# A change to a kernel

A Trainium2 kernel in raw Bass. Each change is traced through the code before it is run; then its result is given, and at the end why.

## The inputs

From the reference program:

~~~python
D_MODEL = 2048
BATCH = 1
SEQ = 256
DEPTH = 2
CHUNK = 64
N_MIXERS = 2
Q_BLOCK = 128
MLA_HEADS = 16
QK_NOPE = 128
QK_ROPE = 64
V_HEAD = 128
Q_LORA = 512
KV_LORA = 512
ROPE_THETA = 10000.0
MLA_QK = QK_NOPE + QK_ROPE
MLA_WIDTH = MLA_HEADS * V_HEAD
MLA_IN = Q_LORA + KV_LORA + QK_ROPE + MLA_WIDTH
ML_HEADS = 8
ML_QK = 128
ML_V = 256
ML_QK_WIDTH = ML_HEADS * ML_QK
ML_WIDTH = ML_HEADS * ML_V
CONV_W = 4
ML_IN = 2 * ML_QK_WIDTH + 2 * ML_WIDTH + 2 * ML_HEADS + ML_WIDTH
ALPHA = (2 * DEPTH) ** 0.25
BETA = (8 * DEPTH) ** -0.25
EPS = 1e-6
DEPTH_2 = 1
HEAD_DIM = 128
N_HEADS_A = D_MODEL // 256
N_KV_A = max(1, N_HEADS_A // 4)
N_HEADS_B = D_MODEL // 256
GRID_W = 64
NA_ROWS = 8
NA_COLS = 16
ROPE_AXIS_DIM = HEAD_DIM // 2
D_FF = -(-(8 * D_MODEL) // (3 * 256)) * 256
NORM_EPS = 1e-6
D_IN = sum(IN_SPLITS)
_drawn_inputs = setup_inputs
def setup_inputs(seed=0):
    out = dict(first_inputs(seed))
    for name, value in second_inputs(seed + 1).items():
        if name != "x":
            out[name + "_2"] = value
    return out
def setup_inputs(seed=0):
    import zlib
    import numpy as np
    out = dict(_drawn_inputs(seed))
    spreads = {}
    factors = {'mla_q_norm': 8.0,
     'mla_kv_norm': 8.0,
     'ml_conv_b': 8.0,
     'ml_head_norm': 8.0,
     'b_ada_2': 3.21,
     'norm1_w_2': 8.0,
     'q_norm_w_2': 8.0,
     'k_norm_w_2': 8.0,
     'nat_rpb_2': 8.0,
     'norm2_w_2': 3.644}
    for name, (base, spread) in spreads.items():
        noise = np.random.default_rng([zlib.crc32(name.encode()), seed]).standard_normal(out[name].shape)
        drawn = base * np.exp(spread * noise) if base else spread * noise
        out[name] = __import__('jax').numpy.asarray(drawn.astype(out[name].dtype))
    for name, factor in factors.items():
        out[name] = (out[name] * factor).astype(out[name].dtype)
    return out
~~~

## The kernel

This version passes the check below. Parts that the changes do not touch are left out, as marked.

~~~python
from contextlib import ExitStack
import concourse.bass as bass
from concourse import mybir
import numpy as np
ALU = mybir.AluOpType
ACT = mybir.ActivationFunctionType
AX_X = mybir.AxisListType.X
F32 = mybir.dt.float32
F32R = mybir.dt.float32r
I32 = mybir.dt.int32
P = 128
SEQ = 256
TOK = SEQ // P
D = 2048
KD = D // P
COLS = 1024
HALF = 512
# ... lines 18 to 39 left out
for _name, _n in (("ident", 128), ("inv_freq", 32), ("causal", 256), ("window", 64), ("zeros", PAD_ROWS * N_A * REL_R // 32),
# ... lines 41 to 63 left out
TURN_PLAN = (
    "c:dve kr@0:act krt@0:act krT@0:act z1@1:act cT@0:split8 qr@1:act qn0@0:act qn1@1:act qrT@0:dve kn0@1:dve "
    "kn1@0:act v0@1:act v1@0:act z0@1:act mo0@1:dve mo1@0:dve "
    "ada1a@1:act x1Ta@1:split5 mlq@0:taps8 x1Tb:split4 mlk@1:taps8 mv0:act gates:dve mv1@1:act mo_0:act mo_1:act mz0:act mz1@0:act "
    "yTa:split8 lo0:dve yTb:split8 lo1@1:dve "
    "ada1@0:dve hTa@1:split5 qa:act hTb:split4 kva@1:act qb:act kb:act g1@1:act qaT@1:act kaT@1:act vb@0:act "
    "ga0@1:act ga1@1:act gb0@1:act gb1:act oa0:dve ob0:dve oa1:dve ob1:dve mTa:split4 wo0:dve mTb:split4 wo1@1:dve "
    "ada2@0:dve h2Ta:split5 ffn0:product1 h2Tb@1:split4 ffn1@1:product1").split() \
# ... lines 72 to 88 left out
LAST_BLOCK = {"c": B_Z, "z1": B_QR, "qr": B_QN, "qn0": B_QN + 4, "qn1": B_KN, "kn0": B_KN + 4, "kn1": B_V,
              "v0": B_V + 4, "v1": B_Z0, "z0": B_MO, "mo0": B_MO + 16, "mo1": B_CONV, "mlq": B_CONV + 16,
              "mlk": B_VOZ, "lo0": B_LO + 16, "lo1": B_QA, "qa": B_KVA, "kva": B_QB, "qb": B_KB, "kb": B_VB,
# ... lines 92 to 99 left out
BANKS_BEFORE = {_name: 4 * _n for _n, _name in enumerate(
    ("cT", "x1Ta", "x1Tb", "yTa", "yTb", "hTa", "hTb", "mTa", "mTb", "h2Ta", "h2Tb"))}
# ... lines 102 to 105 left out
ADA_BESIDE = {"z1": 16, "kv": 12, "z0": 16, "mo0": 16, "mo1": 14, "mlq": 0, "mlk": 4, "mv0": 16, "mv1": 16, "mo_0": 16,
              "mo_1": 16, "mz0": 6, "mz1": 6, "lo0": 16, "lo1": 14,
# ... lines 108 to 136 left out
def two_block_kernel(nc, positions, x, xT, pack, const, gate_b, qk_norm, rpbT, mla_w_in, mla_w_qb, mla_w_kvb,
# ... lines 138 to 141 left out
    with ExitStack() as ctx:
        def at(name, kb, shape, dt=F32):
            return nc.alloc_sbuf_tensor_at(name, shape, dt, offset=BASE + int(kb * K))
# ... lines 145 to 151 left out
        X = at("X", 80, [P, TOK, D])
        ada_raw = at("ada_raw", 96, [P, RING, HALF])
        acc_g = at("acc_g", 104, [P, D])
        acc_s = at("acc_s", 112, [P, 2, D])
# ... lines 156 to 161 left out
        row_w = at("row_w", 128, [P, D])
        row_b = at("row_b", 136, [P, D])
        c_tok = at("c_tok", 144, [P, TOK, 2 * LORA])
        z_tok = at("z_tok", 152, [P, TOK, D])
# ... lines 166 to 183 left out
        oz = at("oz", 176.5, [P, TOK, D])
# ... lines 185 to 187 left out
        h_norm = at("h_norm", 160, [P, TOK, D])
        qa_tok = at("qa_tok", 128, [P, TOK, N_A, HD])
        yaL = at("yaL", 128, [P, N_A, SEQ], F32R)
        g_row = at("g_row", 136, [P, D])
# ... lines 192 to 209 left out
        g2_row = at("g2_row", 96, [P, D])
        final_row = at("final_row", 56, [P, D])
        tmp = at("tmp", 200, [P, COLS])
        ident = at("ident", 204, [P, P])
# ... lines 214 to 219 left out
        mvar = at("mvar", 206.4375, [P, TOK, 2])
        ss = at("ss", 206.46875, [P, 32])
        ra = at("ra", 206.59375, [P, 32])
        ry = at("ry", 206.71875, [P, 32])
# ... lines 224 to 247 left out
        causal = at("causal", 134, [P, SEQ])
        G_col = at("G_col", 135, [P, TOK, ML_H])
        E_col = at("E_col", 135.0625, [P, TOK, ML_H])
        dens = at("dens", 135.125, [P, 16])
        dinv = at("dinv", 135.1875, [P, 16])
        cos2 = at("cos2", 144, [P, TOK, HD // 2])
        sin2 = at("sin2", 144.5, [P, TOK, HD // 2])
        qkn = at("qkn", 145, [P, 2, HD])
# ... lines 256 to 261 stand in the diff
        block_done = sem("block_done")
        tiles_turned = sem("tiles_turned")
        turn_done = sem("turn_done")
        tile_split = sem("tile_split")
        taps_done = sem("taps_done")
        product_done = sem("product_done")
        freed_sem = {"act": sem("act_freed"), "dve": sem("dve_freed"), "split": tile_split, "taps": taps_done,
                     "product": product_done}
# ... lines 270 to 275 left out
        def ev(name):
            if name not in events:
                events[name] = sem("e_" + name)
            return events[name]
# ... lines 280 to 292 left out
        M2 = {n: sem(f"ml_{n}") for n in ("prep", "prepc", "st", "bc", "arg", "exp", "w", "pv", "h", "sq", "y",
                                          "hi")}
        def col(name, k):
            o = PACK[name][0] + k
            return pk[:, o:o + 1]
        def complete(name):
            if name in BANKS_BEFORE:
                return tiles_turned, BANKS_BEFORE[name] + 4
# ... lines 301 to 306 stand in the diff
        def landed(n, j):
            two = max(0, min(n + 1, B_DOWN) - B_FFN)
            two = (two + RING - 1 - j) // RING if two > 0 else 0
            return 16 * (n // RING + 1 + two)
        def acc_part(u):
            vec, part = u // 4, (u % 4) * HALF
            if vec in (2, 5):
# ... lines 314 to 320 stand in the diff
        x_starts = (0, 2, 4, 8, 12, KD)
        X_PARTS = len(x_starts) - 1
        def x_part(q):
            return slice(x_starts[q], x_starts[q + 1])
        def gate_up(g):
            return ps[:, g:g + 4 * HALF].rearrange("p (t c n) -> p t c n", t=TOK, c=2)
        block = ctx.enter_context(nc.Block())
        @block.sync
        def _(sp):
# ... lines 330 to 391 left out
            def input_beside(b):
                if b == 1:
                    sp.wait_ge(A1["summed"], MLA_H)
                if 1 <= b < 5:
                    tok, h = divmod(b - 1, 2)
                    load("x", X[:, tok, h * COLS:(h + 1) * COLS], x[0, tok * P:(tok + 1) * P, h * COLS:(h + 1) * COLS])
            blocks(B_MO + 16, 16, mla_w_out[0], COLS, input_beside)
            def first_rows(b):
                if b == 4:
                    sp.wait_ge(block_done, B_CONV)
                if 4 <= b < 8:
                    half_row("rows0", (row_w, row_b)[(b - 4) // 2], (ln_w, ln_b)[(b - 4) // 2], 0, b % 2)
# ... lines 404 to 411 left out
            def second_constants(b):
                if b == 14:
                    sp.wait_ge(tile_split, SPLIT_BASE["yTb"] + 8)
                if b in (14, 17):
                    half_row("rows1", row_w, ln_w, 1, (b - 14) // 3)
                if b in (20, 23):
                    half_row("rows1", row_b, ln_b, 1, (b - 20) // 3)
# ... lines 419 to 455 left out
            for q in range(2):
                sp.wait_ge(ev(f"result{2 * q}"), 1)
                sp.dma_start(out[0, 0:P, q * COLS:(q + 1) * COLS], X[:, 0, q * COLS:(q + 1) * COLS]) \
                  .then_inc(ev("stored"), 16)
            for c in range(2):
                for q in range(2):
                    cols_ = slice(q * COLS + c * HALF, q * COLS + (c + 1) * HALF)
                    sp.wait_ge(ev(f"result{q}"), 2 + c - q)
                    sp.dma_start(out[0, P:2 * P, cols_], X[:, 1, cols_]).then_inc(ev("stored"), 16)
            sp.wait_ge(ev("stored"), 96)
        @block.gpsimd
        def _(pool):
# ... lines 468 to 497 left out
            load("ident", ident[:, :], cst("ident"))
            load("pos", pos_i[:, :], positions)
            load("inv_freq", inv_freq[:, :], cst("inv_freq"))
            init_acc(0, acc_s[:, :, :].rearrange(flat), 0, 2 * D, 8)
# ... lines 502 to 513 left out
            init_acc(1, acc_g[:, :], 2 * D, D, 12)
# ... lines 515 to 527 left out
            pool.wait_ge(*complete("ada1"))
            pool.wait_ge(tile_split, SPLIT_BASE["hTa"] + 5)
            init_acc(2, acc_s[:, :, :].rearrange(flat), 3 * D, 2 * D, 20)
# ... lines 531 to 542 left out
            pool.wait_ge(ev("x_squares"), 9)
# ... lines 544 to 546 left out
        def _(act):
            own = [0]
            def link(ins):
                own[0] += 1
                ins.then_inc(s_act, 1)
                act.wait_ge(s_act, own[0])
            def hi_block(n, j, count):
# ... lines 554 to 556 left out
                nc.scalar.copy(hi[:, j, :], raw[:, j, :]).then_inc(hi_ready, 1)
# ... lines 558 to 596 left out
            def operand_part(names, part, event, gain, shift):
                name = names[part]
                g = grp(name)
# ... lines 600 to 610 left out
            def half_squares(q, event, scratch, toks=range(TOK)):
                for tok in toks:
                    act.wait_ge(ev(event), 2 * q + tok + 1)
                    nc.scalar.activation(scratch(tok, q), X[:, tok, q * COLS:(q + 1) * COLS], ACT.Square,
                                         accum_out=ss[:, 2 * q + tok:2 * q + tok + 1]).then_inc(ev("x_squares"), 1)
            def rms_tile(n, squares):
                act.wait_ge(ev("x_squares"), squares)
                act.wait_ge(ev("rms"), n)
                for q in range(2):
                    c = slice(q * COLS, (q + 1) * COLS)
                    nc.scalar.mul(h_norm[:, 0, c], X[:, 0, c], ry[:, 0:1]).then_inc(ev("h_norm0"), 1)
            def x_hi(q):
                act.wait_ge(ev(f"xT{q}"), 16)
                nc.scalar.copy(XH[:, x_part(q), :], xT_raw[:, x_part(q), :]).then_inc(ev("x_hi"), 1)
            x_hi(0)
            act.wait_ge(ev("w0_half"), 16)
            nc.scalar.copy(hi[:, 0, 0:HALF], raw[:, 0, 0:HALF]).then_inc(ev("hi0_half"), 1)
            act.wait_ge(w_landed[0], 16)
            nc.scalar.copy(hi[:, 0, HALF:COLS], raw[:, 0, HALF:COLS]).then_inc(hi_ready, 1)
# ... lines 630 to 633 left out
            def inputs_before(b):
                if b % RING == 0:
                    x_hi(b // RING + 1)
                if b == 15:
                    act.wait_ge(ev("small1"), 16)
                    nc.scalar.copy(small_parts[:, :, 0, :], small_raw[:, :, :]).then_inc(ev("small_hi"), 1)
# ... lines 640 to 647 left out
            for i in range(4):
                if i >= 2:
                    act.wait_ge(ev("c_squares"), i - 1)
                nc.scalar.activation(tmp[:, (i % 2) * HALF:(i % 2 + 1) * HALF], ps[:, g + i * HALF:g + (i + 1) * HALF],
                                     ACT.Square, accum_out=ss[:, i:i + 1]).then_inc(ev("c_squares"), 1)
            def key_rope_before(b):
                if b == 9:
                    act.wait_ge(*complete("kr"))
                    nc.scalar.copy(krf[:, :], ps[:, grp("kr"):grp("kr") + SEQ]).then_inc(freed_sem["act"], 1)
# ... lines 657 to 660 left out
            for r in range(2):
                rows_ = slice(r * ROPE, (r + 1) * ROPE)
                ins = nc.scalar.copy(krT[rows_, r, :], ps[rows_, g:g + SEQ])
# ... lines 664 to 666 left out
            g = grp("cT")
# ... lines 668 to 688 left out
            def mla_exp(h):
# ... lines 690 to 692 left out
                for blk, (o, nk) in enumerate(MLA_UNITS):
                    u = 2 * h + blk
                    ins = nc.scalar.activation(prob[:, h % 2, o:o + nk], ps[:, mla_score + o:mla_score + o + nk],
                                               ACT.Exp, bias=nmax[:, u:u + 1], accum_out=rsum[:, u:u + 1])
                ins.then_inc(A1["exped"], 1)
            def mla_copy(h):
# ... lines 699 to 701 left out
                nc.scalar.copy(probT[:, :], ps[:, mla_turned:mla_turned + 3 * P]).then_inc(A1["copied"], 1)
            def mla_hi(h):
                act.wait_ge(A1["backed"], h + 1)
                nc.scalar.copy(YH[:, mla_head(h), :], ps[:, mla_back:mla_back + SEQ]).then_inc(A1["hi"], 1)
# ... lines 706 to 708 left out
            for k in range(24):
# ... lines 710 to 713 left out
                if k == 7:
                    act.wait_ge(ev("z0_half"), 1)
                    nc.scalar.copy(z_tok[:, 0, 0:COLS], T("z0", 0)).then_inc(ev("z0_freed0"), 1)
                if k == 8:
                    act.wait_ge(*complete("z0"))
                    nc.scalar.copy(z_tok[:, 1, 0:COLS], T("z0", 1)).then_inc(freed_sem["act"], 1)
# ... lines 720 to 732 left out
            def norm_first(half):
                xs = X[:, 0, half * COLS:(half + 1) * COLS]
                nc.scalar.activation(xs, xs, ACT.Identity, scale=ry[:, 0:1], bias=shift_col[:, 0:1]) \
# ... lines 736 to 738 left out
            turn("ada1a")
            nc.scalar.copy(mods[:, 0, :], columns("ada1a", 0)).then_inc(freed_sem["act"], 1)
# ... lines 741 to 746 left out
            def conv_before(q):
                g = grp(("mlq", "mlk")[q])
# ... lines 749 to 762 left out
            nc.scalar.copy(small_parts[:, :, 0, :], small_raw[:, :, :]).then_inc(ev("small_hi"), 1)
# ... lines 764 to 785 left out
            def heads_before(b):
# ... lines 787 to 790 left out
                if b >= 9 and (b - 9) % 4 == 0:
                    h = (b - 9) // 4
                    for tok in range(TOK):
# ... lines 794 to 797 left out
                        nc.scalar.activation(tmp[:, (u % 4) * ML_V:(u % 4 + 1) * ML_V], h_tok[:, h, tok, :], ACT.Square,
                                             accum_out=ss[:, u:u + 1]).then_inc(M2["sq"], 1)
# ... lines 800 to 804 left out
            for name, k0, b0, b1 in (("yTa", 0, 3, 8), ("yTb", 8, 8, 16)):
                for k in range(0 if k0 else 2, 8):
                    if k % 2 == 0:
                        bank_turned(name, k // 2)
                    o = grp(name) + k * SEQ
                    nc.scalar.mul(XH[:, k0 + k, :], ps[:, o:o + SEQ], col("head_norm", k0 + k)).then_inc(M2["hi"], 1)
                    if k0 == 0 and k == 3:
                        heads_before(37)
                rest_blocks(B_LO, b0, b1)
# ... lines 814 to 825 stand in the diff
            rms_tile(1, 1)
            act.wait_ge(ev("rms"), 2)
            nc.scalar.mul(h_norm[:, 1, COLS:], X[:, 1, COLS:], ry[:, 1:2]).then_inc(ev("h_norm1_rest"), 1)
            act.wait_ge(freed_sem["dve"], FREED["ada1"][1])
            modulated = (lambda k: A_col[:, k:k + 1], lambda k: mods[:, 0, k:k + 1])
            operand_part(("hTa", "hTb"), 0, "h_full", *modulated)
            rest_blocks(B_QA, 4, 8)
            operand_part(("hTa", "hTb"), 1, "h_full", *modulated)
            rest_blocks(B_QA, 8, 16)
            first4(B_KVA)
            each_tok("qa", lambda t: qa_tok[:, t].rearrange(flat))
# ... lines 837 to 856 left out
            def blk_step(i):
                if i < 32:
# ... lines 859 to 862 left out
                    nc.scalar.activation(prob2[:, i % 3, :], ps[:, o:o + SEQ], ACT.Exp, bias=nmax2[:, i:i + 1],
                                         accum_out=rsum2[:, i:i + 1]).then_inc(A3["exped"], 1)
                if i >= 3 and i % 2 and i < 34:
# ... lines 866 to 869 left out
                    nc.scalar.copy(probT2[:, :, :].rearrange(flat), ps[:, turn_slot:turn_slot + HALF]) \
                      .then_inc(A3["copied"], 1)
                if i >= 4 and i % 2 == 0:
# ... lines 873 to 875 left out
                    nc.scalar.copy(H[:, hh, :], ps[:, value_slot:value_slot + SEQ]).then_inc(A3["hi"], 1)
# ... lines 877 to 903 left out
            for name in ("mTa", "mTb"):
                g = grp(name)
                for k in range(4):
                    k0 = (8 if name == "mTb" else 0) + 2 * k
                    bank_turned(name, k)
                    nc.scalar.copy(XH[:, k0:k0 + 2, :].rearrange(flat), ps[:, g + k * HALF:g + (k + 1) * HALF]) \
# ... lines 910 to 916 left out
            half_squares(0, "x3", lambda t, q: h_norm[:, t, q * COLS:(q + 1) * COLS])
            rest(B_WO + 16, 16)
            scratch = lambda t, q: h_norm[:, t, q * COLS:(q + 1) * COLS]
# ... lines 920 to 926 left out
            act.wait_ge(freed_sem["dve"], FREED["ada2"][1])
# ... lines 928 to 932 left out
            def ffn_hi(p):
                act.wait_ge(ev("ffn_turned"), p + 1)
                g = grp(f"ffn{p}")
                nc.scalar.copy(FH[:, 4 * p:4 * p + 4, :].rearrange(flat), ps[:, g:g + COLS]) \
# ... lines 937 to 957 left out
            for tok in range(TOK):
                if tok == 0:
                    half_squares(1, "x4", lambda t, q: xsq[:, 2 * t + q, :], (tok,))
                else:
                    for c in range(2):
                        act.wait_ge(ev("x4"), 4 + c)
                        nc.scalar.activation(xsq[:, 3, c * HALF:(c + 1) * HALF],
                                             X[:, 1, COLS + c * HALF:COLS + (c + 1) * HALF], ACT.Square,
                                             accum_out=ss[:, 3 * (c + 1):3 * (c + 1) + 1]).then_inc(ev("x_squares"), 1)
                    act.wait_ge(ev("last_weighted"), 1)
                    nc.scalar.mul(X[:, 0, COLS:], X[:, 0, COLS:], ry[:, 0:1]).then_inc(ev("result2"), 1)
                act.wait_ge(ev("rms"), 5 + tok)
                for c in range(tok + 1):
                    cols_ = slice(c * HALF, (c + 1) * HALF) if tok else slice(0, COLS)
                    nc.scalar.mul(X[:, tok, cols_], X[:, tok, cols_], ry[:, tok:tok + 1]).then_inc(ev("result0"), 1)
        @block.vector
        def _(dve):
# ... lines 975 to 981 left out
            def link(ins):
                after(mark(ins))
            def lo_block(n, j):
                dve.wait_ge(hi_ready, n + 1)
                nc.vector.tensor_tensor(lo[:, j, :], raw[:, j, :], hi[:, j, :].bitcast(F32), ALU.subtract) \
# ... lines 987 to 1022 left out
            def turn(name):
                dve.wait_ge(*complete(name))
                return grp(name)
# ... lines 1026 to 1028 left out
            def rsqrt(n, scale, src, event=None, at=0):
                a, y, t = ra[:, at:at + n], ry[:, at:at + n], rt[:, at:at + n]
                if n == 1:
# ... lines 1032 to 1036 left out
                    link(nc.vector.scalar_tensor_tensor(out=y, in0=t, scalar=3.0, in1=y, op0=ALU.subtract,
                                                        op1=ALU.mult))
                    link(nc.vector.scalar_tensor_tensor(out=t, in0=y, scalar=a, in1=y, op0=ALU.mult, op1=ALU.mult))
                    link(nc.vector.scalar_tensor_tensor(out=t, in0=t, scalar=40.0 / 3.0, in1=t, op0=ALU.subtract,
# ... lines 1041 to 1070 left out
            def residual(name, q, between=skip):
                turn(name)
                for tok in range(TOK):
                    xs = X[:, tok, q * COLS:(q + 1) * COLS]
# ... lines 1075 to 1085 left out
            def last_residual(name, tok):
# ... lines 1087 to 1090 left out
                xs = X[:, tok, COLS:]
# ... lines 1092 to 1103 left out
            def split_operand(part, event, n0, first_lo=False):
                for k, n in ((0, 1), (1, 1), (2, 2), (4, 2), (6, 2)) if part == 0 else ((k, 2) for k in range(8, 16, 2)):
# ... lines 1106 to 1111 left out
                    nc.vector.tensor_tensor(l, src, h.bitcast(F32), ALU.subtract).then_inc(tile_split, 1)
# ... lines 1113 to 1115 left out
            def x_lo(q):
                dve.wait_ge(ev("x_hi"), q + 1)
                nc.vector.tensor_tensor(XL[:, x_part(q), :], xT_raw[:, x_part(q), :],
                                        XH[:, x_part(q), :].bitcast(F32), ALU.subtract).then_inc(ev("x_lo"), 1)
            x_lo(0)
            dve.wait_ge(ev("hi0_half"), 1)
            nc.vector.tensor_tensor(lo[:, 0, 0:HALF], raw[:, 0, 0:HALF], hi[:, 0, 0:HALF].bitcast(F32),
                                    ALU.subtract).then_inc(ev("lo0_half"), 1)
            dve.wait_ge(hi_ready, 1)
            nc.vector.tensor_tensor(lo[:, 0, HALF:COLS], raw[:, 0, HALF:COLS], hi[:, 0, HALF:COLS].bitcast(F32),
                                    ALU.subtract).then_inc(lo_ready, 1)
# ... lines 1127 to 1164 left out
            def key_lo():
                dve.wait_ge(ev("small_hi"), 1)
                nc.vector.tensor_tensor(small_parts[:, :, 1, :], small_raw[:, :, :],
                                        small_parts[:, :, 0, :].bitcast(F32), ALU.subtract).then_inc(ev("small_lo"), 1)
            def fold_table():
                dve.wait_ge(ev("ident"), 16)
# ... lines 1171 to 1267 left out
            def mla_lo(h):
                dve.wait_ge(A1["hi"], h + 1)
                hd = mla_head(h)
                nc.vector.tensor_tensor(YL[:, hd, :], ps[:, mla_back:mla_back + SEQ], YH[:, hd, :].bitcast(F32),
                                        ALU.subtract).then_inc(A1["lo"], 1)
# ... lines 1273 to 1308 left out
            def quarter(name, tok, c, event):
                dve.wait_ge(*event)
                for cc in c:
                    xs = X[:, tok, COLS + cc * HALF:COLS + (cc + 1) * HALF]
                    o = grp(name) + (2 * tok + cc) * HALF
                    ins = nc.vector.scalar_tensor_tensor(out=xs, in0=xs, scalar=ALPHA, in1=ps[:, o:o + HALF],
# ... lines 1315 to 1320 left out
                    mark(nc.vector.bn_stats(st[:, tok, 2 + cc, :], xs))
            quarter("mo1", 0, (0, 1), (ev("mo1_half"), 1))
            quarter("mo1", 1, (0,), (ev("mo1_three"), 1))
            def statistics(tok):
                after(own[0])
                link(nc.vector.bn_aggr(mvar[:, tok, :], st[:, tok, :, :]))
                rsqrt(1, 1.0, mvar[:, tok, 1:2], at=tok)
            statistics(0)
            nc.vector.scalar_tensor_tensor(out=shift_col[:, 0:1], in0=mvar[:, 0, 0:1], scalar=-1.0, in1=ry[:, 0:1],
# ... lines 1330 to 1332 left out
            for half in range(2):
                xs = X[:, 1, half * COLS:(half + 1) * COLS]
                nc.vector.tensor_scalar(xs, xs, mvar[:, 1, 0:1], ry[:, 1:2], ALU.subtract, ALU.mult) \
                  .then_inc(ev("normed1"), 1)
            split_operand(0, "x1_full", B_CONV, first_lo=True)
            def x1_rows(i):
                def do():
# ... lines 1340 to 1348 left out
                    nc.vector.tensor_tensor(X[:, tok, :], X[:, tok, :], (row_b if i % 2 else row_w)[:, :],
# ... lines 1350 to 1355 left out
            def conv_before(q):
                g = grp(("mlq", "mlk")[q])
# ... lines 1358 to 1374 left out
            nc.vector.tensor_tensor(small_parts[:, :, 1, 0:40], small_raw[:, :, 0:40],
                                    small_parts[:, :, 0, 0:40].bitcast(F32), ALU.subtract).then_inc(ev("small_lo"), 1)
# ... lines 1377 to 1393 left out
            link(nc.vector.scalar_tensor_tensor(out=gf[:, :], in0=gf[:, :], scalar=0.0, in1=ge[:, :], op0=ALU.min,
                                                op1=ALU.subtract))
            link(nc.vector.tensor_tensor_scan(gF[:, :], gM[:, :], gf[:, :], 0.0, ALU.mult, ALU.add))
            link(nc.vector.tensor_tensor(gi[:, :], gi[:, :], gF[:, :], ALU.subtract))
# ... lines 1398 to 1451 left out
            def norm_factors(u0):
# ... lines 1453 to 1455 left out
                rsqrt(8, 1.0 / ML_V, ss[:, u0:u0 + 8])
            def gated(u0, n):
                dve.wait_ge(ev("z_used"), 1 + u0 // 8)
                for u in range(u0, u0 + n):
                    h, tok = u // 2, u % 2
                    o = oz[:, tok, h * ML_V:(h + 1) * ML_V]
                    nc.vector.scalar_tensor_tensor(out=o, in0=h_tok[:, h, tok, :], scalar=ry[:, u % 8:u % 8 + 1], in1=o,
# ... lines 1463 to 1481 left out
            def split_y(name, k0, ks):
                for k in ks:
                    o = grp(name) + k * SEQ
# ... lines 1485 to 1488 left out
                    nc.vector.scalar_tensor_tensor(out=XL[:, k0 + k, :], in0=ps[:, o:o + SEQ],
                                                   scalar=col("head_norm", k0 + k),
                                                   in1=XH[:, k0 + k, :].bitcast(F32), op0=ALU.mult, op1=ALU.subtract) \
# ... lines 1492 to 1507 left out
            residual("lo0", 0, lambda: rest_blocks(B_LO + 16, 4, 5, 16, "lo1"))
# ... lines 1509 to 1515 left out
            rest_blocks(B_LO + 16, 5, 16, 16, "lo1")
            def rms_token(tok, n_squares, src):
                dve.wait_ge(ev("x_squares"), n_squares)
                if src is None:
                    src = ss[:, 4 + tok:5 + tok]
                    link(nc.vector.tensor_tensor(src, ss[:, tok:tok + 1], ss[:, 2 + tok:3 + tok], ALU.add))
                rsqrt(1, 1.0 / D, src, ev("rms"), at=tok)
            def normalise_second(halves):
                for half in halves:
# ... lines 1525 to 1546 stand in the diff
            split_operand(0, "h_full", B_QA)
            rest_blocks(B_QA, 4, 8, 16)
            split_operand(1, "h_full", B_QA)
            rest_blocks(B_QA, 8, 16, 16, beside=("qa", 4))
            first4(B_KVA)
            rest(B_KVA, 8, "kva")
            first4(B_QB)
            def norm_heads(x, heads, which):
                sq = tmp[:, 0:heads * HD].rearrange("p (h e) -> p h e", e=HD)
                def squares():
                    link(nc.vector.tensor_tensor(sq, x, x, ALU.mult))
                    link(nc.vector.tensor_reduce(ss[:, 0:heads], sq, AX_X, ALU.add))
                def scale():
                    rsqrt(heads, 1.0 / HD, ss[:, 0:heads])
                    link(nc.vector.tensor_tensor(x, x, ry[:, 0:heads].unsqueeze(2).broadcast_to([P, heads, HD]),
# ... lines 1562 to 1567 left out
            def rope_heads(x, heads, tok, event):
# ... lines 1569 to 1581 left out
                def sums():
                    mark(nc.vector.tensor_tensor(x0, t[0], t[1], ALU.subtract))
# ... lines 1584 to 1620 left out
            def blk_maximum(i):
                if i >= 5 and i % 2:
# ... lines 1623 to 1625 left out
                    nc.vector.tensor_tensor(L[:, hh, :], ps[:, value_slot:value_slot + SEQ],
                                            H[:, hh, :].bitcast(F32), ALU.subtract).then_inc(A3["lo"], 1)
# ... lines 1628 to 1661 left out
            def split_merged(name, k):
                g = grp(name)
                k0 = (8 if name == "mTb" else 0) + 2 * k
                dve.wait_ge(ev("m_hi"), k0 // 2 + 1)
                nc.vector.tensor_tensor(XL[:, k0:k0 + 2, :].rearrange(flat), ps[:, g + k * HALF:g + (k + 1) * HALF],
                                        XH[:, k0:k0 + 2, :].rearrange(flat).bitcast(F32), ALU.subtract) \
# ... lines 1668 to 1700 left out
            def gated_token(name, q, tok, row, event):
                xs = X[:, tok, q * COLS:(q + 1) * COLS]
# ... lines 1703 to 1708 left out
                nc.vector.tensor_tensor(xs, xs, tmp[:, :], ALU.add).then_inc(ev(event), 1)
# ... lines 1710 to 1721 left out
            rms_token(0, 5, None)
# ... lines 1723 to 1725 left out
            rms_token(1, 6, None)
            normalise_second((0,))
            modulation("ada2", "norm2", True)
            normalise_second((1,))
            split_operand(0, "h2_full", B_FFN)
            def ffn_product(p):
                up = gate_up(grp(f"ffn{p}"))[:, :, 1, :]
# ... lines 1733 to 1735 left out
            def ffn_lo(p):
                g = grp(f"ffn{p}")
                dve.wait_ge(ev("ffn_hi"), p + 1)
                nc.vector.tensor_tensor(FL[:, 4 * p:4 * p + 4, :].rearrange(flat), ps[:, g:g + COLS],
                                        FH[:, 4 * p:4 * p + 4, :].rearrange(flat).bitcast(F32),
                                        ALU.subtract).then_inc(product_done, 1)
# ... lines 1742 to 1759 left out
            dve.wait_ge(ev("x_squares"), 8)
# ... lines 1761 to 1768 left out
            def last_quarter(c):
                dve.wait_ge(*(complete("down1") if c else (ev("down1_three"), 1)))
                cols_ = slice(COLS + c * HALF, COLS + (c + 1) * HALF)
# ... lines 1772 to 1774 left out
                nc.vector.tensor_tensor(X[:, 1, cols_], X[:, 1, cols_], t, ALU.add).then_inc(ev("x4"), 1)
            last_quarter(0)
            last_quarter(1)
            dve.wait_ge(ev("x_squares"), 10)
            link(nc.vector.tensor_tensor(ss[:, 3:4], ss[:, 3:4], ss[:, 1:2], ALU.add))
            dve.wait_ge(ev("x_squares"), 11)
            link(nc.vector.tensor_tensor(ss[:, 6:7], ss[:, 6:7], ss[:, 3:4], ALU.add))
            rms_token(1, 11, ss[:, 6:7])
            for c in range(2):
                cols_ = slice(COLS + c * HALF, COLS + (c + 1) * HALF)
# ... lines 1785 to 1788 left out
        def _(pe):
            mm = nc.tensor.matmul
            def start(name):
                if LAST_IN_GROUP[name] is not None:
                    kind, n = FREED[LAST_IN_GROUP[name]]
                    pe.wait_ge(freed_sem[kind], n)
                return grp(name)
# ... lines 1796 to 1906 left out
            def unread(o, n):
                for _i in range(n):
                    mm(ps[:, o:o + P], ones[:, :], ones[:, :], start=True, stop=True, skip_group_check=True)
            def first_block(g, b):
                for c in range(2):
                    for w, xs in ((hi, (XH, XL)), (lo, (XH,))):
# ... lines 1913 to 1916 left out
                        for x in xs:
                            pe.wait_ge(ev("x_hi" if x is XH else "x_lo"), 1)
                            for tok in range(TOK):
                                o = g + (2 * tok + c) * HALF
                                ins = mm(ps[:, o:o + HALF], x[:, b, tok * P:(tok + 1) * P],
                                         w[:, b, c * HALF:(c + 1) * HALF], start=(b == 0 and w is hi and x is XH),
                                         stop=False, skip_group_check=True)
                ins.then_inc(block_done, 1)
            pe.wait_ge(ev("ones"), 1)
            unread(grp("z1"), 9)
# ... lines 1927 to 1930 left out
            def key_rope_after(b):
                if b == 4:
                    small_linear("kr", ROPE, 1)
                if b == 7:
# ... lines 1935 to 1937 left out
                    for tok in range(TOK):
                        ins = mm(ps[:, g + 2 * tok * HALF:g + 2 * tok * HALF + ROPE], krf[:, tok * P:(tok + 1) * P],
                                 fold[:, :], start=True, stop=True, skip_group_check=True)
# ... lines 1941 to 1957 left out
            def mla_scores(h):
# ... lines 1959 to 1964 left out
                for blk, (o, nk) in enumerate(MLA_UNITS):
                    t = slice(blk * P, (blk + 1) * P)
                    dst = ps[:, mla_score + o:mla_score + o + nk]
                    mm(dst, qT[:, hd, t], kT[:, hd, 0:nk], start=(blk == 0), stop=False, skip_group_check=True)
                    ins = mm(dst, qrT[:, hd // 2, t], krT[:, hd % 2, 0:nk], start=False, stop=True,
                             skip_group_check=True)
                ins.then_inc(A1["scored"], 1)
            def mla_turns(h):
# ... lines 1973 to 1975 left out
                for n in range(3):
                    ins = nc.tensor.transpose(ps[:, mla_turned + n * P:mla_turned + (n + 1) * P],
                                              prob[:, h % 2, n * P:(n + 1) * P], ident[:, :])
                ins.then_inc(A1["turned"], 1)
            def mla_values(h):
# ... lines 1981 to 1984 left out
                for n, (tok, keys) in enumerate(((0, 0), (1, 0), (1, 1))):
                    o = mla_value + tok * P
                    ins = mm(ps[:, o:o + P], probT[:, n * P:(n + 1) * P], v_tok[:, keys, hd * P:(hd + 1) * P],
                             start=(n == 0), stop=(tok == keys), skip_group_check=True)
                ins.then_inc(A1["summed"], 1)
            def mla_backs(h):
# ... lines 1991 to 1993 left out
                for tok in range(TOK):
                    ins = nc.tensor.transpose(ps[:, mla_back + tok * P:mla_back + (tok + 1) * P],
                                              y_tok[:, (2 * h + tok) % 4, :], ident[:, :])
# ... lines 1997 to 2008 left out
            def z_part(b, tok):
                if tok == 0:
                    pe.wait_ge(lo_ready, B_Z0 + b + 1)
                ins = token_part(grp("z0"), 16, XH, XL, b, tok)
# ... lines 2013 to 2016 left out
            def out_part(b, tok):
# ... lines 2018 to 2024 left out
                ins = token_part(grp("mo0"), 16, YH, YL, b, tok, row=mla_head(b))
# ... lines 2026 to 2046 left out
            def ada_columns(name, vecs, units):
                g = start(name)
                pe.wait_ge(ada_used, 16 * units)
                for n, vec in enumerate(vecs):
                    for k in range(KD):
                        o = g + (KD * n + k) * COPIES[name]
                        ins = mm(ps[:, o:o + COPIES[name]], acc_s[:, vec, k * P:(k + 1) * P],
                                 ones[:, 0:COPIES[name]], start=True, stop=True, skip_group_check=True)
                done(ins)
            ada_columns("ada1a", (0,), 4)
            start("x1Ta")
            x1_ready = [(ev("normed0"), 1), (ev("normed1"), 1)]
            turn_first("x1Ta", X, x1_ready, [(k, t) for k in range(8) for t in range(TOK)])
# ... lines 2060 to 2063 left out
            transposes("x1Tb", operand_tiles(X, 8))
# ... lines 2065 to 2069 left out
            def prepare_heads():
                pe.wait_ge(freed_sem["act"], FREED["mo_1"][1])
                pe.wait_ge(ev("exp_m"), 1)
                for n, src in enumerate((gi, gF)):
                    for tok in range(TOK):
                        o = 6 * HALF + 16 * n + 8 * tok
                        ins = nc.tensor.transpose(ps[:, o:o + 8], src[:, tok * P:(tok + 1) * P], ident[0:8, 0:8])
# ... lines 2077 to 2079 left out
            def head_scores(h):
# ... lines 2081 to 2083 left out
                mm(ps[:, b:b + SEQ], select[:, h, :], ge[:, :], start=True, stop=True,
                   skip_group_check=True).then_inc(M2["bc"], 1)
# ... lines 2086 to 2089 left out
                mm(ps[:, b:b + SEQ], kk[:, 0:P], qq, start=True, stop=True, skip_group_check=True)
                mm(ps[:, b + SEQ:b + SEQ + P], kk[:, P:SEQ], qq[:, P:SEQ], start=True, stop=True,
                   skip_group_check=True).then_inc(M2["st"], 1)
            def head_values(h):
                pe.wait_ge(M2["w"], h + 1)
                d = decay[:, h % 2, :]
                for tok in range(TOK):
# ... lines 2097 to 2102 left out
                    for n, (w, s) in enumerate(parts):
                        ins = mm(ps[:, b:b + ML_V + 1], w, mv[:, s, h, :], start=(n == 0),
                                 stop=(n == len(parts) - 1), skip_group_check=True)
# ... lines 2106 to 2125 left out
            token_major("lo0", B_LO, 16, XH, XL, y_tiles, blocks=(6, 16))
            token_major("lo1", B_LO + 16, 16, XH, XL, half_done=True)
            def ada_row(name, units):
                g = start(name)
                pe.wait_ge(ada_used, 16 * units)
                for n in range(4):
                    ins = mm(ps[:, g + n * HALF:g + (n + 1) * HALF], ones[:, :], acc_g[:, n * HALF:(n + 1) * HALF],
                             start=True, stop=True, skip_group_check=True)
# ... lines 2134 to 2141 stand in the diff
            token_major("qa", B_QA, 16, XH, XL, h_tiles, blocks=(0, 5))
            pe.wait_ge(ev("h_norm0"), 2)
            pe.wait_ge(ev("h_norm1_rest"), 1)
            transposes("hTb", operand_tiles(h_norm, 8))
            token_major("qa", B_QA, 16, XH, XL, h_tiles, blocks=(5, 16))
            token_major("kva", B_KVA, 8, XH, XL, per_block=2)
            feature_major("qb", B_QB, 16, XH, XL)
            feature_major("kb", B_KB, 16, XH, XL)
# ... lines 2150 to 2161 left out
            def blk_step(i):
                if i == 0:
                    pe.wait_ge(freed_sem["act"], FREED["vb"][1])
                if i < 32:
                    h, t = (i % 16) // 2, slice(i % 2 * P, (i % 2 + 1) * P)
# ... lines 2167 to 2170 left out
                    mm(ps[:, o:o + SEQ], q, k, start=True, stop=True, skip_group_check=True).then_inc(A3["scored"], 1)
                if i >= 4 and i % 2 == 0:
# ... lines 2173 to 2177 left out
                    for t in range(TOK):
                        v = vb_tok[:, t, h * HD:(h + 1) * HD] if h < N_A \
                            else kva_tok[:, t, N_KV + (h - N_A) // (N_A // N_KV), :]
                        ins = mm(ps[:, o:o + SEQ], v, probT2[:, t, :], start=(t == 0), stop=(t == TOK - 1),
                                 skip_group_check=True)
                    ins.then_inc(A3["summed"], 1)
                if 2 <= i < 34:
# ... lines 2185 to 2188 left out
                    for t in range(TOK):
                        o = turn_slot + t * SEQ + u % 2 * P
                        ins = nc.tensor.transpose(ps[:, o:o + P], prob2[:, u % 3, t * P:(t + 1) * P], ident[:, :])
                    ins.then_inc(A3["turned"], 1)
            def gate_slot(slot):
                q, r = divmod(slot, 16)
                name, n0 = ("ga0", "ga1", "gb0")[q], B_MERGE + 16 * q
                g = grp(name)
# ... lines 2197 to 2237 left out
            ada_columns("ada2", (0, 1), 20)
            start("h2Ta")
            turn_first("h2Ta", h_norm, h2_ready, [(k, t) for k in range(8) for t in range(TOK)])
            def turn_product(p):
                pe.wait_ge(ev("ffn_product"), p + 1)
                g = grp(f"ffn{p}")
                for f in range(4):
                    for tok in range(TOK):
                        o = g + f * SEQ + tok * P
                        ins = nc.tensor.transpose(ps[:, o:o + P], tmp[:, tok * HALF + f * P:tok * HALF + (f + 1) * P],
                                                  ident[:, :])
# ... lines 2249 to 2255 left out
            transposes("h2Tb", operand_tiles(h_norm, 8))
# ... lines 2257 to 2266 left out
def shape_constants():
# ... lines 2268 to 2271 left out
    put("ident", np.eye(P))
# ... lines 2273 to 2279 left out
    tok = np.arange(SEQ)
# ... lines 2281 to 2286 left out
_OUTS = [((1, SEQ, D), "float32")]
def kernel(**inputs):
# ... lines 2289 to 2297 left out
    args = {
# ... lines 2299 to 2307 left out
        "final_w": i["final_w_2"].reshape(1, D),
# ... lines 2309 to 2321 left out
~~~

## The check

Each version is built for the chip and then run in the instruction-level simulator with its race detector on. The run must end, and the outputs must be finite and agree with the reference within bounds. A version can fail by a data race, a semaphore race, a deadlock, NaN or inf, wrong values, a read of memory that it has not written, or a refusal by the build. The simulator fills memory that was never written with NaN and refuses most reads of bytes that still belong to an earlier tile. The race detector takes semaphore waits and drains, with what follows from them, as order. Queue order serves between TensorE's matmuls and transposes, except in the row-tile case below; on another engine it does not order a compute instruction's write after an earlier compute instruction's read, whatever the distance. It also counts as data races, when nothing orders them, two engines on one PSUM bank and 32-partition quadrant, reads included; two matmuls from different row tiles of one tiling mode into one bank and quadrant; and two Pool instructions in which different Q7 cores both read or both write the same 16 partitions, the cores being counted from each operand's start partition. A wait on an engine's compute instruction covers its earlier compute instructions. Most reads of SBUF or PSUM bytes last written under another tensor's name are refused, padding included.

## Change 1, to the kernel above

~~~diff
--- before.py
+++ after.py
@@ -256,6 +256,7 @@
         window = at("window", 195.25, [P, GRID_W])
         padded = nc.dram_tensor("padded_bias", [2, 2 * GRID_W - 1, N_A * REL_R], F32, kind="Internal").ap()
         rope2 = at("rope2", 146, [P, 2, HALF])
+        scale0 = at("scale0", 196, [P, P])
         ps = ctx.enter_context(nc.psum_tensor("ps", [P, 8 * HALF], F32))
         w_landed = [sem(f"w_landed{i}") for i in range(RING)]
         hi_ready, lo_ready = sem("hi_ready"), sem("lo_ready")
@@ -301,6 +302,8 @@
             return (block_done, LAST_BLOCK[name]) if name in LAST_BLOCK else (turn_done, TURN_COUNT[name])
         def grp(name):
             return GROUP[name] * 4 * HALF
+        def row0_at(q):
+            return 2 * HALF if q == 0 else grp("lo1")
         def T(name, tok, w=COLS):
             g = grp(name) + tok * 2 * HALF
             return ps[:, g:g + w]
@@ -314,7 +317,7 @@
                 return acc_g[:, part:part + HALF], 1 if vec == 2 else 3
             return acc_s[:, vec % 3, part:part + HALF], 0 if vec < 2 else 2
         flat = "p a b -> p (a b)"
-        COPIES = {"ada1a": P, "ada1": P, "ada2": P // 2}
+        COPIES = {"ada1a": P, "ada1": P // 2, "ada2": P // 2}
         def columns(name, n):
             o = grp(name) + KD * n * COPIES[name]
             return ps[:, o:o + KD * COPIES[name]].rearrange("p (k c) -> p k c", k=KD)[:, :, 0]
@@ -814,12 +817,16 @@
             first4(B_LO + 16)
             rest(B_LO + 16, 16)
             first4(B_QA)
-            act.wait_ge(ev("x2_rows"), 1)
-            nc.scalar.activation(h_norm[:, 0, :], X[:, 0, :], ACT.Square, accum_out=ss[:, 0:1]) \
-              .then_inc(ev("x_squares"), 1)
+            for q in range(2):
+                act.wait_ge(ev("row_made"), q + 1)
+                cols_ = slice(q * COLS, (q + 1) * COLS)
+                nc.scalar.activation(h_norm[:, 0, cols_], ps[:, row0_at(q):row0_at(q) + COLS], ACT.Square,
+                                     accum_out=ss[:, 2 * q:2 * q + 1]) \
+                  .then_inc(ev("x_squares" if q else "first_squares"), 1)
+                nc.scalar.copy(X[:, 0, cols_], ps[:, row0_at(q):row0_at(q) + COLS]).then_inc(ev("row_copied"), 1)
             for q in range(2):
                 cols_ = slice(q * COLS, (q + 1) * COLS)
-                act.wait_ge(ev("x2_rows"), 2 + q)
+                act.wait_ge(ev("x2_rows"), 1 + q)
                 nc.scalar.activation(h_norm[:, 1, cols_], X[:, 1, cols_], ACT.Square,
                                      accum_out=ss[:, 1 + 2 * q:2 + 2 * q]) \
                   .then_inc(ev("x_squares" if q else "first_squares"), 1)
@@ -1525,22 +1532,30 @@
                     cols_ = slice(half * COLS, (half + 1) * COLS)
                     nc.vector.tensor_scalar(h_norm[:, 1, cols_], X[:, 1, cols_], ry[:, 1:2], None, ALU.mult) \
                       .then_inc(ev("h_norm1"), 1)
+            def x2_weighted(tok):
+                for q in range(2):
+                    xs = X[:, tok, q * COLS:(q + 1) * COLS]
+                    nc.vector.scalar_tensor_tensor(out=xs, in0=xs, scalar=mvar[:, tok, 0:1],
+                                                   in1=row_w[:, q * COLS:(q + 1) * COLS], op0=ALU.subtract,
+                                                   op1=ALU.mult).then_inc(ev(f"x2_weighted{tok}"), 1)
             def x2_rows(tok):
-                link(nc.vector.scalar_tensor_tensor(out=X[:, tok, :], in0=X[:, tok, :], scalar=mvar[:, tok, 0:1],
-                                                    in1=row_w[:, :], op0=ALU.subtract, op1=ALU.mult))
-                for q in range(tok + 1):
-                    cols_ = slice(q * COLS, (q + 1) * COLS) if tok else slice(0, D)
+                for q in range(2):
+                    cols_ = slice(q * COLS, (q + 1) * COLS)
+                    dve.wait_ge(ev(f"x2_weighted{tok}"), q + 1)
                     nc.vector.scalar_tensor_tensor(out=X[:, tok, cols_], in0=X[:, tok, cols_],
                                                    scalar=ry[:, tok:tok + 1], in1=row_b[:, cols_], op0=ALU.mult,
                                                    op1=ALU.add).then_inc(ev("x2_rows"), 1)
             last_residual("lo1", 0)
+            nc.vector.tensor_scalar(scale0[:, :], ident[:, :], ry[:, 0:1], None, ALU.mult).then_inc(ev("scale0"), 1)
             dve.wait_ge(ev("rows1"), 64)
-            x2_rows(0)
+            x2_weighted(0)
             last_residual("lo1", 1)
+            x2_weighted(1)
             x2_rows(1)
-            rms_token(0, 1, ss[:, 0:1])
+            dve.wait_ge(ev("first_squares"), 1)
+            rms_token(0, 1, None)
             modulation("ada1", "norm1", False)
-            dve.wait_ge(ev("first_squares"), 1)
+            dve.wait_ge(ev("first_squares"), 2)
             rms_token(1, 2, None)
             normalise_second((0,))
             lo_block(B_QA, 0)
@@ -2134,8 +2149,24 @@
                 done(ins)
             h_ready = [(ev("h_norm0"), 1), (ev("h_norm1"), 1)]
             first_token, second_token = ([(k, tok) for k in range(8)] for tok in range(TOK))
+            pe.wait_ge(ev("rows1"), 64)
+            pe.wait_ge(ev("scale0"), 1)
+            start("ada1")
+            for n in range(4):
+                o = row0_at(n // 2) + n % 2 * HALF
+                mm(ps[:, o:o + HALF], ident[:, :], row_b[:, n * HALF:(n + 1) * HALF], start=True, stop=False,
+                   skip_group_check=True)
+            for n in range(4):
+                o = row0_at(n // 2) + n % 2 * HALF
+                pe.wait_ge(ev("x2_weighted0"), n // 2 + 1)
+                ins = mm(ps[:, o:o + HALF], scale0[:, :], X[:, 0, n * HALF:(n + 1) * HALF], start=False, stop=True,
+                         skip_group_check=True)
+                if n % 2:
+                    ins.then_inc(ev("row_made"), 1)
             ada_columns("ada1", (1,), 8)
-            unread(start("hTa"), 28)
+            start("hTa")
+            pe.wait_ge(ev("row_copied"), 2)
+            unread(grp("hTa"), 8)
             turn_first("hTa", h_norm, h_ready, first_token)
             turn_first("hTa", h_norm, h_ready, second_token)
             h_tiles = chunks_ready("hTa")
~~~

### Trace

1. The diff, hunk by hunk.
 - `scale0` is added: 196 KiB, [P, P] fp32, 512 bytes, ending at 196.5.
 - `row0_at(q)` is added: PSUM column 1024 for q=0, `grp("lo1")` for q=1.
 - `COPIES["ada1"]` goes from 128 to 64, so the columns of `ada1` span 16*64 = 1024 floats.
 - ACT: the token-0 square now reads PSUM in two halves into `ss[:, 0]` and `ss[:, 2]`, each followed by a copy into `X[:, 0]`. The `x2_rows` waits become 1 and 2.
 - DVE: `x2_weighted` is split out, `x2_rows(0)` is gone, `scale0` is made, and the waits on `first_squares` become 1 then 2.
 - PE: eight matmuls build token 0's row in PSUM, and `unread` before `hTa` falls from 28 to 8.

2. Which banks are used? `lo1@1` gives `grp("lo1")` = 2048, and `ada1@0` gives 0. `row0_at(0)` = 1024 is banks 2 and 3; `row0_at(1)` = 2048 is banks 4 and 5. The `ada1` columns now take 0..1023, banks 0 and 1. Token 0 of `lo1` occupies banks 4 and 5, token 1 banks 6 and 7 (`grp(name) + (2 * tok + cc) * HALF`). No bank is shared between the row and `ada1`.

3. Could PE overwrite `lo1` token 0 before DVE has read it? PE does `pe.wait_ge(ev("scale0"), 1)`. The `scale0` instruction follows `last_residual("lo1", 0)` on DVE, and a wait on it covers that engine's earlier compute instructions. Banks 4 and 5 are therefore free. Banks 2 and 3 belonged to the group's last user, whose freeing `start("ada1")` waits for. DVE's read of token 1 touches banks 6 and 7 only. This closes.

4. Accumulation. The four first matmuls use `start=True`, each over a full 512-column bank: n=0 bank 2, n=1 bank 3, n=2 bank 4, n=3 bank 5. The Trainium skill's PSUM page says `first_mm` clears a whole bank on the written quadrants; no other start hits these banks before the second pass with `start=False`. The `ada1` starts come later, in banks 0 and 1. The value is row_b + diag(ry) * ((X - mean) * row_w), the same formula as the old `x2_rows(0)`. All operands are fp32, so the types pair. This closes.

5. Who writes the operands? `row_b` comes from the four `rows1` loads: 4*16 = 64, matching `pe.wait_ge(ev("rows1"), 64)`. `scale0` is written in full by DVE and waited for. Other names that may lie at 196..196.5 KiB are left out; `window` ends at 195.5, `oz` at 192.5 and `tmp` begins at 200. `X[:, 0]` halves come from `x2_weighted(0)`: n=0,1 wait for 1, and n=2,3 wait for 2. This closes on the printed lines.

6. Does anything deadlock? DVE: residual 0, `scale0`, `rows1`, two weighted writes, residual 1, `x2_weighted(1)`, `x2_rows(1)`; none of these printed waits needs the new ACT or PE events. PE then gives `row_made` 1 and 2; ACT gives `first_squares` 1, `x_squares` 1, `row_copied` 2. ACT's `x2_rows` waits of 1 and 2 match the two increments of `x2_rows(1)`. DVE meets `first_squares` 1, `x_squares` 1, then 2 and 2. `x_squares` still totals 2 here, so the later 5 and 6 hold. No printed line waits for `x2_rows` 3. No cycle is visible.

7. Same-engine hazards on DVE. `x2_rows(1)` reads what `x2_weighted(1)` wrote, behind `dve.wait_ge(ev(f"x2_weighted{tok}"), q + 1)`. The later write of `ry[:, 0:1]` in `rms_token(0, ...)` must follow the read by `scale0`: the chain `scale0` → PE → `row_made` → ACT → `x_squares` 1 orders it. `ss[:, 4:5]` = `ss[:, 0]` + `ss[:, 2]`: the first is covered by `first_squares` 1, the second by `x_squares` 1. `modulation` reads banks 0 and 1 with step 64, matching `COPIES`. All close.

8. PSUM reuse by `hTa` and `qa`. PE waits `row_copied` 2 before `unread(grp("hTa"), 8)`, so ACT's reads of banks 2 to 5 are complete before any overwrite. `qa` follows in PE's queue and inherits this. This closes.

9. ACT's new writes to `X[:, 0]`. ACT's copy of half q follows `row_made` q+1, which is raised on the last matmul that reads that half, so the overwrite is ordered after PE's read. Who reads the copied halves next? `rms_tile(1, 1)` on ACT: `nc.scalar.mul(h_norm[:, 0, c], X[:, 0, c], ry[:, 0:1])`. Is there a wait between?
 - ACT order: Square q=0 (`first_squares` 1), copy q=0 (`row_copied` 1), Square q=1 (`x_squares` 1), copy q=1 (`row_copied` 2), token-1 Square q=0 (`first_squares` 2), token-1 Square q=1 (`x_squares` 2), mul q=0, mul q=1.
 - Half 0: `act.wait_ge(ev("x_squares"), squares)` with squares = 1 covers Square q=1, and hence the earlier copy q=0. Ordered.
 - Half 1: `x_squares` 1 is raised by the instruction before copy q=1, so it does not cover that copy. `rms` 1 comes from DVE's `rms_token(0, 1, None)`, which waited only for `first_squares` 1 and `x_squares` 1. The `x2_rows` waits come from DVE writes that do not depend on the copy. `row_copied` is waited for by PE alone, and none of ACT's waits before the second mul follows from that PE wait.
 So copy q=1 writing `X[:, 0, 1024:2048]` and mul q=1 reading it have no semaphore path.

10. Can queue order serve instead? The check takes semaphore waits and drains as order, and names queue order only for TensorE. The Trainium skill's VectorE page measures stale same-engine reads without a semaphore, the ScalarE accumulator case included; it also says an intervening DVE op removed it, and here two Squares and a mul lie between. That is a measurement of silicon, not an order that the check promises. The code itself waits at distance: the `c_squares` loop waits `i - 1` before reusing a `tmp` half two activations later. The previous version had DVE write this half, and ACT waited `x2_rows` 1 before its square, so the hazard is new.

11. Other remaining places. The scratch halves `h_norm[:, 0, cols_]` are written by the Squares and rewritten by the muls; `x_squares` 1 covers both. `row_b`'s later overwrite as `g_row` is in left-out lines. Timing makes the values themselves likely right, since the copy precedes the mul by a long DVE chain.

12. Weighing. The arithmetic, banks, counts and PE reuse hold. The one fault met is the read of `X[:, 0, 1024:2048]` by ACT's second mul after ACT's own copy, with the only nearby wait meeting an increment placed one instruction too early. It is missing on every schedule. The forecast is a data race report; the residual doubt is whether the detector accepts a ScalarE read after a write three instructions back.

Verdict before the run: it fails with a data race (chance of passing: 27 in 100).

### Result

The version failed with a data race.

~~~text
RaceCondition: Single-core race (core 0)
READ(X_54) without proper synchronization with prior op WRITE(X_54) which is Activation instruction #484, but this READ is only synchronized with Activation instructions through #483.
Prior Instruction I-4127 : ACT TensorCopy out=[dt.float32@X_54_set+1024:[[4096, 128], [1, 1024]]] in=[dt.float32@ps_set+2048:[[4096, 128], [1, 1024]]]  update:S[e_row_copied]++1
Current Instruction I-4135 : ACT Activation out=[dt.float32@h_norm_90_set+1024:[[4096, 128], [1, 1024]]] in=[dt.float32@X_54_set+1024:[[4096, 128], [1, 1024]], 0, dt.float32@ry_126_set:[[32, 128], [1, 1]], 0] func=ActivationFunctionType.Identity  update:S[e_h_norm0]++1
~~~

## Trying a fix

Step 9 found this. I-4127, the WRITE, Activation #484, is copy q=1; I-4135, the READ, is mul q=1, synchronized only through #483, the Square raising `x_squares` 1. A repair needs ACT to wait for `row_copied` 2 before `rms_tile(1, 1)`; both copies are then covered.

~~~diff
--- before.py
+++ after.py
@@ -831,4 +831,5 @@
                                      accum_out=ss[:, 1 + 2 * q:2 + 2 * q]) \
                   .then_inc(ev("x_squares" if q else "first_squares"), 1)
+            act.wait_ge(ev("row_copied"), 2)
             rms_tile(1, 1)
             act.wait_ge(ev("rms"), 2)
~~~

`row_copied` reaches 2 only when copy q=1 completes, so both muls follow both copies. The two increments come from earlier ACT instructions and are the only printed ones, so the wait adds no cycle and leaves every count alone. What remains is a second fault that the first hid: a left-out wait on `x2_rows`, a later load over `row_b` beside PE's new read, or another tensor at 196 KiB. A pass is likelier than not. Chance of passing: 85 in 100.

The patched version passed the check.

The run confirms that a wait on the second copy itself removes the reported race and that no further fault shows in the simulator; the patched version was not run on a chip. The patch cures the fault. The first mul needs only the first copy, already covered, so for that mul the wait is stricter than needed. Raising `x_squares` after that copy, by swapping Square and copy, would by the same rule order the reported read without a new wait on ACT, so for that read alone the word "needs" in the try is too strong; but PE's wait for `row_copied` 2 would then no longer cover Square q=1's read of banks 4 and 5, and this variant was not run.

## Why change 1 failed

The deciding rule is the check's: a wait on an engine's compute instruction covers that instruction and its earlier compute instructions, and between two ACT compute instructions queue order is no cover. Before the change DVE wrote the row, and ACT waited `act.wait_ge(ev("x2_rows"), 1)`. Harm on a chip is unclear: the Trainium skill's VectorE page measures a stale ScalarE accumulator operand with no semaphore between neighbouring instructions, but here other ACT instructions lie between.

The trace in hindsight. Step 9 decided it, down to the half of the row. The result settles the doubt of steps 10 and 12: the detector does not accept a ScalarE read four instructions after an uncovered write on ACT. Two details are wrong, neither touching the verdict: step 12 puts the write three instructions back, but two Squares and a mul lie between, so it is four; step 5 gives `row_b` all four `rows1` loads, but two of them fill `row_w`, though the count of 64 is right. Step 3 rested partly on left-out lines for the earlier users of banks 2 and 3, step 5 on left-out names near 196 KiB, step 11 on the left-out overwrite of `row_b`; the patched version, which keeps all of these, passed in the simulator.

To carry over. When a write moves onto the engine that later reads it, and that engine is not TensorE, check that the read comes after a drain or after a wait on the write, on a later compute instruction of that engine, or on something that follows from one of these. An increment on an instruction before the write does not cover it.
